# Sample attention stage: ring-reload waits on the sync engine, the transpose of the running maximum, and a small extra GpSimd instruction ahead of the probability copies

A Trainium2 kernel in raw Bass, reviewed for correctness before it was run.

## The reference

~~~python
import math
import jax, jax.numpy as jnp
from jax import lax
import numpy as np
D_MODEL = 1024
BATCH = 1
SEQ = 1024
DEPTH = 1
DEC_BATCH = 8
DEC_SEQ = 8
PAST_LEN = 4096
PAGE_SIZE = 128
N_META = 16
N_HEADS = 8
QK_NOPE = 64
QK_ROPE = 32
QK_HEAD = QK_NOPE + QK_ROPE
V_HEAD = D_MODEL // N_HEADS
Q_LORA = 3 * D_MODEL // 8
KV_LORA = D_MODEL // 4
POOL_WIDTH = D_MODEL // 2
POOL_WINDOWS = (2, 4, 8, 16)
POOL_GROUPS = len(POOL_WINDOWS)
POOL_GROUP_WIDTH = POOL_WIDTH // POOL_GROUPS
POOL_GROUP_OUT = D_MODEL // POOL_GROUPS
POOL_STATE = max(POOL_WINDOWS) - 1
D_FF = 4 * D_MODEL
ROPE_BASE = 10000.0
EPS = 1e-6
Q_BLOCK = 128
SCALE = QK_HEAD ** -0.5
IN_WIDTHS = (POOL_WIDTH, Q_LORA, KV_LORA, QK_ROPE, 2 * D_MODEL)
D_IN = sum(IN_WIDTHS)
IN_SPLITS = tuple(int(s) for s in np.cumsum(IN_WIDTHS)[:-1])
kernel_name = "hybrid_pool_mla_decoder_step"
def rms_norm(x, g):
    xf = x.astype(jnp.float32)
    y = xf * lax.rsqrt(jnp.mean(xf * xf, axis=-1, keepdims=True) + EPS)
    return (y * g.astype(jnp.float32)).astype(x.dtype)
def head_gain(g_nope, g_rope_pair):
    return jnp.concatenate([g_nope, g_rope_pair, g_rope_pair])
def rope_tables(pos):
    inv = ROPE_BASE ** (-jnp.arange(0, QK_ROPE, 2, dtype=jnp.float32) / QK_ROPE)
    ang = pos.astype(jnp.float32)[:, None] * inv[None, :]
    cos = jnp.concatenate([jnp.cos(ang), jnp.cos(ang)], axis=-1)
    sin = jnp.concatenate([jnp.sin(ang), jnp.sin(ang)], axis=-1)
    return cos, sin
def apply_rope(x, cos, sin):
    xf = x.astype(jnp.float32)
    x1, x2 = xf[..., :QK_ROPE // 2], xf[..., QK_ROPE // 2:]
    rot = jnp.concatenate([-x2, x1], axis=-1)
    return (xf * cos + rot * sin).astype(x.dtype)
def mixer_inputs(xn, pos, w_in, g_q_lat, w_uq, g_kv_lat, g_qn_nope, g_qn_rope):
    proj = xn @ w_in
    u_pool, q_lat, c_kv, k_r, gate_logits = jnp.split(proj, IN_SPLITS, axis=-1)
    cos, sin = rope_tables(pos)
    q = rms_norm(q_lat, g_q_lat) @ w_uq
    q = q.reshape(*xn.shape[:-1], N_HEADS, QK_HEAD)
    q = jnp.concatenate([q[..., :QK_NOPE], apply_rope(q[..., QK_NOPE:], cos[:, None, :], sin[:, None, :])], axis=-1)
    q = rms_norm(q, head_gain(g_qn_nope, g_qn_rope))
    c_kv = rms_norm(c_kv, g_kv_lat)
    k_r = apply_rope(k_r, cos, sin)
    return u_pool, q, c_kv, k_r, gate_logits
def mla_keys(c_kv, k_r, w_uk, g_kn_nope, g_kn_rope):
    k_nope = jnp.einsum('...tr,rhd->...thd', c_kv, w_uk)
    k_rope = jnp.broadcast_to(k_r[..., None, :], k_nope.shape[:-1] + (QK_ROPE,))
    k = jnp.concatenate([k_nope, k_rope], axis=-1)
    return rms_norm(k, head_gain(g_kn_nope, g_kn_rope))
def prompt_attention(q, c_kv, k_r, w_uk, w_uv, g_kn_nope, g_kn_rope):
    B, T = q.shape[0], q.shape[1]
    k = mla_keys(c_kv, k_r, w_uk, g_kn_nope, g_kn_rope)
    v = jnp.einsum('btr,rhv->bthv', c_kv, w_uv)
    n_blk = -(-T // Q_BLOCK)
    pad = n_blk * Q_BLOCK - T
    qb = jnp.pad(q, ((0, 0), (0, pad), (0, 0), (0, 0)))
    qb = qb.reshape(B, n_blk, Q_BLOCK, N_HEADS, QK_HEAD).transpose(1, 0, 2, 3, 4)
    k_pos = jnp.arange(T)
    def block(args):
        qi, blk = args
        q_pos = blk * Q_BLOCK + jnp.arange(Q_BLOCK)
        s = jnp.einsum('bqhd,bkhd->bhqk', qi, k, preferred_element_type=jnp.float32) * SCALE
        s = jnp.where(k_pos[None, :] <= q_pos[:, None], s, -jnp.inf)
        p = jax.nn.softmax(s, axis=-1).astype(v.dtype)
        return jnp.einsum('bhqk,bkhv->bqhv', p, v)
    o = lax.map(block, (qb, jnp.arange(n_blk)))
    o = o.transpose(1, 0, 2, 3, 4).reshape(B, n_blk * Q_BLOCK, N_HEADS * V_HEAD)
    return o[:, :T]
def sample_attention(q, c_new, kr_new, cache_kv_latent, cache_k_rope, page_table,
                     w_uk, w_uv, g_kn_nope, g_kn_rope):
    past = page_table.shape[1] * PAGE_SIZE
    S = q.shape[1]
    k_pos = jnp.arange(past + S)
    q_pos = past + jnp.arange(S)
    mask = k_pos[None, :] <= q_pos[:, None]
    def one_seq(args):
        pt, qi, ci, kri = args
        c_all = jnp.concatenate([cache_kv_latent[pt].reshape(past, KV_LORA).astype(ci.dtype), ci], axis=0)
        kr_all = jnp.concatenate([cache_k_rope[pt].reshape(past, QK_ROPE).astype(kri.dtype), kri], axis=0)
        k = mla_keys(c_all, kr_all, w_uk, g_kn_nope, g_kn_rope)
        s = jnp.einsum('qhd,khd->hqk', qi, k, preferred_element_type=jnp.float32) * SCALE
        s = jnp.where(mask[None], s, -jnp.inf)
        p = jax.nn.softmax(s, axis=-1).astype(c_all.dtype)
        ctx = jnp.einsum('hqk,kr->qhr', p, c_all)
        return jnp.einsum('qhr,rhv->qhv', ctx, w_uv).reshape(S, N_HEADS * V_HEAD)
    return lax.map(one_seq, (page_table, q, c_new, kr_new))
def pool_mixer(u, prefix, pos, w_pool_map, pool_scale):
    B, T = u.shape[0], u.shape[1]
    full = jnp.concatenate([prefix, u], axis=1).astype(jnp.float32)
    cs = jnp.concatenate([jnp.zeros((B, 1, POOL_WIDTH), jnp.float32), jnp.cumsum(full, axis=1)], axis=1)
    start = POOL_STATE + 1
    means = []
    for g, w in enumerate(POOL_WINDOWS):
        c0, c1 = g * POOL_GROUP_WIDTH, (g + 1) * POOL_GROUP_WIDTH
        win = cs[:, start:start + T, c0:c1] - cs[:, start - w:start - w + T, c0:c1]
        cnt = jnp.minimum(w, pos + 1).astype(jnp.float32)[None, :, None]
        means.append(win / cnt)
    d = (jnp.concatenate(means, axis=-1) - u.astype(jnp.float32)).astype(u.dtype)
    d = d.reshape(B, T, POOL_GROUPS, POOL_GROUP_WIDTH)
    out = jnp.einsum('btgc,gcd->btgd', d, w_pool_map).reshape(B, T, D_MODEL)
    return out * pool_scale
def merge_and_mlp(x, pool_out, attn_out, gate_logits, w_o, g_mlp, w_ff1, w_ff2):
    g = jax.nn.sigmoid(gate_logits.astype(jnp.float32)).astype(x.dtype)
    g_pool, g_att = g[..., :D_MODEL], g[..., D_MODEL:]
    h = x + (g_pool * pool_out + g_att * attn_out) @ w_o
    z = jax.nn.relu(rms_norm(h, g_mlp) @ w_ff1)
    return h + (z * z) @ w_ff2
def setup_inputs(seed: int = 0) -> dict:
    key = jax.random.key(seed)
    ks = jax.random.split(key, 26)
    n_pages = PAST_LEN // PAGE_SIZE
    n_used = DEC_BATCH * n_pages
    n_phys = n_used + n_used // 4
    f32 = jnp.float32
    def nrm(k, shape, scale):
        return jax.random.normal(k, shape, f32) * scale
    def gain(k, n):
        return 1.0 + 0.1 * jax.random.normal(k, (n,), f32)
    page_table = jax.random.permutation(ks[5], n_phys)[:n_used].reshape(DEC_BATCH, n_pages).astype(jnp.int32)
    return {
        "x_prompt": nrm(ks[0], (BATCH, SEQ, D_MODEL), 1.0),
        "x_sample": nrm(ks[1], (DEC_BATCH, DEC_SEQ, D_MODEL), 1.0),
        "cache_kv_latent": nrm(ks[2], (n_phys, PAGE_SIZE, KV_LORA), 1.0),
        "cache_k_rope": nrm(ks[3], (n_phys, PAGE_SIZE, QK_ROPE), 1.0),
        "state_pool": nrm(ks[4], (DEC_BATCH, POOL_STATE, POOL_WIDTH), 1.0),
        "page_table": page_table,
        "meta_tokens": nrm(ks[6], (N_META, D_MODEL), 1.0),
        "g_attn": gain(ks[7], D_MODEL),
        "w_in": nrm(ks[8], (D_MODEL, D_IN), D_MODEL ** -0.5),
        "g_q_lat": gain(ks[9], Q_LORA),
        "w_uq": nrm(ks[10], (Q_LORA, N_HEADS * QK_HEAD), Q_LORA ** -0.5),
        "g_kv_lat": gain(ks[11], KV_LORA),
        "g_qn_nope": gain(ks[12], QK_NOPE),
        "g_qn_rope": gain(ks[13], QK_ROPE // 2),
        "w_uk": nrm(ks[14], (KV_LORA, N_HEADS, QK_NOPE), KV_LORA ** -0.5),
        "g_kn_nope": gain(ks[15], QK_NOPE),
        "g_kn_rope": gain(ks[16], QK_ROPE // 2),
        "w_uv": nrm(ks[17], (KV_LORA, N_HEADS, V_HEAD), KV_LORA ** -0.5),
        "w_pool_map": nrm(ks[18], (POOL_GROUPS, POOL_GROUP_WIDTH, POOL_GROUP_OUT), POOL_GROUP_WIDTH ** -0.5),
        "pool_scale": gain(ks[19], D_MODEL),
        "w_o": nrm(ks[20], (D_MODEL, D_MODEL), D_MODEL ** -0.5),
        "g_mlp": gain(ks[21], D_MODEL),
        "w_ff1": nrm(ks[22], (D_MODEL, D_FF), D_MODEL ** -0.5),
        "w_ff2": nrm(ks[23], (D_FF, D_MODEL), D_FF ** -0.5),
    }
def reference(x_prompt, x_sample, cache_kv_latent, cache_k_rope, state_pool, page_table,
              meta_tokens, g_attn, w_in, g_q_lat, w_uq, g_kv_lat, g_qn_nope, g_qn_rope,
              w_uk, g_kn_nope, g_kn_rope, w_uv, w_pool_map, pool_scale, w_o, g_mlp, w_ff1, w_ff2):
    B = x_prompt.shape[0]
    meta = jnp.broadcast_to(meta_tokens.astype(x_prompt.dtype)[None], (B, N_META, D_MODEL))
    xp = jnp.concatenate([meta, x_prompt], axis=1)
    T = xp.shape[1]
    pos_p = jnp.arange(T)
    xn_p = rms_norm(xp, g_attn)
    u_p, q_p, c_p, kr_p, gl_p = mixer_inputs(xn_p, pos_p, w_in, g_q_lat, w_uq, g_kv_lat, g_qn_nope, g_qn_rope)
    pool_p = pool_mixer(u_p, jnp.zeros((B, POOL_STATE, POOL_WIDTH), u_p.dtype), pos_p, w_pool_map, pool_scale)
    att_p = prompt_attention(q_p, c_p, kr_p, w_uk, w_uv, g_kn_nope, g_kn_rope)
    y_full = merge_and_mlp(xp, pool_p, att_p, gl_p, w_o, g_mlp, w_ff1, w_ff2)
    y_prompt = y_full[:, N_META:]
    pool_state_prompt = u_p[:, T - POOL_STATE:]
    past = page_table.shape[1] * PAGE_SIZE
    S = x_sample.shape[1]
    pos_s = past + jnp.arange(S)
    xn_s = rms_norm(x_sample, g_attn)
    u_s, q_s, c_s, kr_s, gl_s = mixer_inputs(xn_s, pos_s, w_in, g_q_lat, w_uq, g_kv_lat, g_qn_nope, g_qn_rope)
    prefix = state_pool.astype(u_s.dtype)
    pool_s = pool_mixer(u_s, prefix, pos_s, w_pool_map, pool_scale)
    att_s = sample_attention(q_s, c_s, kr_s, cache_kv_latent, cache_k_rope, page_table,
                             w_uk, w_uv, g_kn_nope, g_kn_rope)
    y_sample = merge_and_mlp(x_sample, pool_s, att_s, gl_s, w_o, g_mlp, w_ff1, w_ff2)
    pool_state_sample = jnp.concatenate([prefix, u_s], axis=1)[:, -POOL_STATE:]
    return (y_prompt, y_sample, c_p, kr_p, pool_state_prompt, c_s, kr_s, pool_state_sample)
_drawn_inputs = setup_inputs
def setup_inputs(seed=0):
    import zlib
    import numpy as np
    out = dict(_drawn_inputs(seed))
    spreads = {}
    factors = {'cache_kv_latent': 4.093,
     'cache_k_rope': 7.526,
     'g_q_lat': 8.0,
     'g_qn_nope': 8.0,
     'g_qn_rope': 8.0,
     'g_kn_nope': 8.0,
     'g_kn_rope': 8.0}
    for name, (base, spread) in spreads.items():
        noise = np.random.default_rng([zlib.crc32(name.encode()), seed]).standard_normal(out[name].shape)
        drawn = base * np.exp(spread * noise) if base else spread * noise
        out[name] = __import__('jax').numpy.asarray(drawn.astype(out[name].dtype))
    for name, factor in factors.items():
        out[name] = (out[name] * factor).astype(out[name].dtype)
    return out
~~~

## The kernel before

This version passed the check below.

Parts that the change does not touch are left out, as marked.

~~~python
from contextlib import ExitStack
import numpy as np
import concourse.bass as bass
from concourse import mybir
from concourse.alu_op_type import AluOpType as ALU
ACT = mybir.ActivationFunctionType
F32 = mybir.dt.float32
F32R = mybir.dt.float32r
I32 = mybir.dt.int32
AX = mybir.AxisListType
RMAX = bass.bass_isa.ReduceOp.max
P = 128
D = 1024
KD = D // P
SEQ = 1024
META = 16
TP = SEQ + META
NSEQ = 8
NNEW = 8
TS = NSEQ * NNEW
H = 8
NOPE = 64
ROPE = 32
QK = NOPE + ROPE
QL = 384
KV = 256
LAT = QL + KV + ROPE
POOL = 512
VH = 128
FF = 4096
PAST = 4096
PAGE = 128
NPAGE = PAST // PAGE
GP = 4
NG = NSEQ * NPAGE // GP
GS = NPAGE // GP
RING = 2 * GS
LAG = GS + 4
WINDOWS = (2, 4, 8, 16)
STATE = 15
SCALE = float(QK) ** -0.5
EPS = 1e-6
NEG = -1e30
TOK = SEQ + TS
TOKM = TOK + META
FB = 256
INNER_ROPE_TILES = 10
# ... lines 48 to 57 left out
def allocator(nc, ctx):
    def sb(name, shape, dt=F32):
        return ctx.enter_context(nc.sbuf_tensor(name, list(shape), dt))
    def sem(name):
        return nc.alloc_semaphore(name)
# ... lines 63 to 76 left out
def load_constants(nc, A, C):
    with ExitStack() as ctx:
# ... lines 79 to 97 left out
        @block.gpsimd
        def _(pool):
            nc.gpsimd.memset(C["ident"][:], 0.0).then_inc(zeroed, 1)
            pool.wait_ge(zeroed, 1)
            nc.gpsimd.affine_select(out=C["ident"][:], in_=C["ident"][:], compare_op=ALU.not_equal, fill=1.0,
                                    base=0, pattern=[[-1, P]], channel_multiplier=1)
# ... lines 104 to 110 left out
def front(nc, A, C, ps, tag, tiles, wlh, wll, w_uq, w_uk, w_ukh, w_ukl, cTh, cTl, qT, kT, qk, ckr, wraw):
    N = len(tiles)
    NP = min(2, N)
    WR = wraw.shape[1]
    with ExitStack() as ctx:
# ... lines 116 to 158 left out
        @block.gpsimd
        def _(pool):
            for i, (_s, r, _t, _c, _q, c_out, kr_out) in enumerate(tiles):
                pool.wait_ge(s["ropek"], i + 1)
                pool.dma_start(c_out, ckr[0:r, i % 2, 0:KV]).then_inc(out_done[i % 2], 16)
                pool.dma_start(kr_out, ckr[0:r, i % 2, KV:KV + ROPE]).then_inc(out_done[i % 2], 16)
            for j in range(2):
                if N > j:
                    pool.wait_ge(out_done[j], 32 * ((N - j + 1) // 2))
        @block.scalar
        def _(act):
# ... lines 170 to 252 left out
        def _(dve):
            def rope_of(tt, r):
                return C["rope"][0:r, 64 * tt:64 * tt + 32], C["rope"][0:r, 64 * tt + 32:64 * tt + 64]
            for g in range(-1, N + 2):
                i = g + 1
                if i < N:
                    r = tiles[i][1]
                    dve.wait_ge(s["ssx"], i + 1)
                    nc.vector.tensor_scalar(st[0:r, i, 1:2], st[0:r, i, 0:1], 1.0 / D, EPS, ALU.mult, ALU.add).then_inc(s["vx"], 1)
                i = g - 2
                if 0 <= i < N:
# ... lines 264 to 267 left out
                    b32 = lambda ap, w, r=r: ap.unsqueeze(1).broadcast_to([r, H, w])
                    nc.vector.tensor_tensor(rt[0:r, 0], q_rope, b32(cos, ROPE), ALU.mult).then_inc(s["ropet"], 1)
                    nc.vector.tensor_tensor(rt[0:r, 1, :, 0:16], q_rope[:, :, 16:32], b32(sin[:, 0:16], 16),
                                            ALU.mult).then_inc(s["ropet"], 1)
                    nc.vector.tensor_tensor(rt[0:r, 1, :, 16:32], q_rope[:, :, 0:16], b32(sin[:, 16:32], 16),
                                            ALU.mult).then_inc(s["ropet"], 1)
                    dve.wait_ge(s["ropet"], 3 * i + 3)
                    nc.vector.tensor_tensor(q_rope, rt[0:r, 0], rt[0:r, 1], ALU.add).then_inc(s["roped"], 1)
                    nc.vector.tensor_copy(qk[0:r, par, 1, :, NOPE:QK], b32(ckr[0:r, i % 2, KV:KV + ROPE], ROPE)).then_inc(s["roped"], 1)
                i = g + 1
                if i < N:
# ... lines 279 to 283 left out
                    nc.vector.scalar_tensor_tensor(out=xn[0:r, :], in0=x[0:r, i % 2, :], scalar=st[0:r, i, 9:10],
                                                   in1=C["g_attn"][0:r, :], op0=ALU.mult, op1=ALU.mult).then_inc(s["xnd"], 1)
                i = g - 2
                if 0 <= i < N:
                    r, par = tiles[i][1], i % NP
                    S = lambda a, b, i=i, r=r: st[0:r, i, a:b]
# ... lines 290 to 292 left out
                    dve.wait_ge(s["ssh"], i + 1)
                    nc.vector.tensor_scalar(S(32, 48), S(16, 32), 1.0 / QK, EPS, ALU.mult, ALU.add).then_inc(s["vh"], 1)
                    dve.wait_ge(s["sh"], i + 1)
                    nc.vector.reciprocal(S(64, 80), S(48, 64)).then_inc(s["rh"], 1)
                    dve.wait_ge(s["rh"], i + 1)
                    allh = qk[0:r, par].rearrange("p a h d -> p (a h) d")
                    nc.vector.tensor_tensor(allh, allh, S(64, 80).unsqueeze(2).broadcast_to([r, 2 * H, QK]),
                                            ALU.mult).then_inc(s["norm"], 1)
                i = g
                if 0 <= i < N:
                    r = tiles[i][1]
                    dve.wait_ge(s["ss2"], 2 * i + 2)
                    nc.vector.tensor_scalar(st[0:r, i, 5:6], st[0:r, i, 3:4], 1.0 / QL, EPS, ALU.mult, ALU.add).then_inc(s["v2"], 1)
                    nc.vector.tensor_scalar(st[0:r, i, 6:7], st[0:r, i, 4:5], 1.0 / KV, EPS, ALU.mult, ALU.add).then_inc(s["v2"], 1)
                i = g + 1
                if i < N:
# ... lines 309 to 321 left out
                if 0 <= i < N:
# ... lines 323 to 329 left out
                    nc.vector.scalar_tensor_tensor(out=qln[0:r, :], in0=lat[0:r, 0:QL], scalar=st[0:r, i, 10:11],
                                                   in1=C["g_ql"][0:r, :], op0=ALU.mult, op1=ALU.mult).then_inc(s["latn"], 1)
                    nc.vector.scalar_tensor_tensor(out=ckr[0:r, i % 2, 0:KV], in0=lat[0:r, QL:QL + KV], scalar=st[0:r, i, 11:12],
                                                   in1=C["g_kv"][0:r, :], op0=ALU.mult, op1=ALU.mult).then_inc(s["latn"], 1)
                    kr = lat[0:r, QL + KV:LAT]
                    nc.vector.tensor_tensor(krt[0:r, 0, :], kr, cos, ALU.mult).then_inc(s["latn"], 1)
                    nc.vector.tensor_tensor(krt[0:r, 1, 0:16], kr[:, 16:32], sin[:, 0:16], ALU.mult).then_inc(s["latn"], 1)
                    nc.vector.tensor_tensor(krt[0:r, 1, 16:32], kr[:, 0:16], sin[:, 16:32], ALU.mult).then_inc(s["latn"], 1)
                    dve.wait_ge(s["latn"], 5 * i + 5)
                    nc.vector.tensor_tensor(ckr[0:r, i % 2, KV:KV + ROPE], krt[0:r, 0, :], krt[0:r, 1, :],
# ... lines 340 to 432 left out
def sample_prepare(nc, C, ps, B):
    with ExitStack() as ctx:
# ... lines 435 to 446 left out
        @block.gpsimd
        def _(pool):
            nc.gpsimd.memset(mask[:], 0.0).then_inc(zeroed, 1)
            nc.gpsimd.memset(f32(B["qrz"][:]), 0.0).then_inc(zeroed, 1)
            pool.wait_ge(zeroed, 2)
            nc.gpsimd.affine_select(out=mask[:], in_=mask[:], compare_op=ALU.is_ge, fill=NEG, base=0,
                                    pattern=[[0, H], [1, NNEW]], channel_multiplier=-1).then_inc(masked, 1)
# ... lines 454 to 458 left out
        def _(dve):
            nc.vector.memset(B["c_new"][:], 0.0).then_inc(z2, 1)
            nc.vector.memset(B["s_new"][:], NEG).then_inc(z2, 1)
            nc.vector.tensor_tensor(B["fold"][:], C["ident"][:, 0:H * NNEW], C["ident"][:, H * NNEW:P], ALU.add).then_inc(z2, 1)
            dve.wait_ge(z2, 1)
            nc.vector.memset(B["c_new"][:, :, KV:KV + 1], 1.0).then_inc(z2, 1)
            dve.wait_ge(qrh_c, 1)
            for b in range(NSEQ):
                per_seq = lambda ap: ap.rearrange("p (h q) -> p h q", h=H)
                nc.vector.scalar_tensor_tensor(out=per_seq(qrl[:, b, :]),
                                               in0=ps[0:ROPE, 7, :].rearrange("p (h b q) -> p b h q", h=H, b=NSEQ)[:, b],
                                               scalar=C["gqk_rope"][:, 0:1], in1=per_seq(f32(qrh[:, b, :])),
                                               op0=ALU.mult, op1=ALU.subtract).then_inc(qrl_c, 1)
            for j in range(4):
                dve.wait_ge(wt_p, j + 1)
# ... lines 474 to 510 left out
        def _(pe):
# ... lines 512 to 527 left out
            for b in range(NSEQ):
                for h in range(H):
                    new = slice(NNEW * b, NNEW * (b + 1))
                    last = nc.tensor.matmul(ps[0:NNEW, 6, (b * H + h) * NNEW:(b * H + h + 1) * NNEW],
                                            B["kT"][:, h, new], B["qT"][:, h, new], start=True, stop=True)
            last.then_inc(new_p, 1)
def sample_attention(nc, A, C, ps, B):
    HQ = H * NNEW
    HALF = H // 2 * NOPE
    NP = 4
    parts = [slice(2 * GP * i, 2 * GP * (i + 1)) for i in range(NP)]
    with ExitStack() as ctx:
        sb, sem = stage_allocator(nc, ctx)
        c_ring, kr_ring = sb("c_ring", [P, RING, GP, KV]), sb("kr_ring", [P, GS, GP, ROPE])
        cTh = sb("cTh", [P, 2, 2, GP * PAGE], F32R)
        cTl = sb("cTl", [P, 2, 2, GP * PAGE], F32R)
        krTh = sb("krTh", [P, 2, PAGE], F32R)
        krTl = sb("krTl", [P, 2, PAGE], F32R)
        sq = sb("sq", [P, 2, H * NOPE])
        krsq = sb("krsq", [P, 2, GP, ROPE])
        krss = sb("krss", [P, 2, GP])
        ss = sb("ss", [P, 2, GP * H])
        var = sb("var", [P, 2, GP * H])
        sd = sb("sd", [P, 2, GP * H])
        rinv = sb("rinv", [P, 2, GP * H])
        prob = sb("prob", [P, 2, NPAGE + 1, HQ])
        rope = C["g_attn"][:, 0:2 * GP * HQ].rearrange("p (a n) -> p a n", a=2)
        summed = C["g_attn"][:, 2 * GP * HQ:4 * GP * HQ].rearrange("p (a n) -> p a n", a=2)
        most = sb("most", [P, GP, HQ])
        lmax = sb("lmax", [P, 2, HQ])
        gmax = sb("gmax", [P, 2, HQ])
        top = sb("top", [HQ, 1])
        diag = sb("diag", [HQ, HQ])
        ones = sb("ones", [HQ, P])
        eps = sb("eps", [P, 1])
        rden = sb("rden", [HQ, NSEQ])
        ch, cl = sb("ch", [P, 2, GP, KV + 2], F32R), sb("cl", [P, 2, GP, KV + 2], F32R)
        craw = sb("craw", [P, KV + 1])
        prob_hl = sb("prob_hl", [P, NPAGE, 2, HQ], F32R)
        group_in = [sem(f"group_in{k}") for k in range(RING)]
        S = {k: sem("sa_" + k) for k in (
            "transposed", "hi", "lo", "krt", "krhi", "krlo", "q", "kn", "sq", "ssq", "rope", "ropec", "summed", "krsq", "krss",
            "var", "sd", "rinv", "scaled", "most", "newcopied", "pair", "lmax", "turned", "top", "diag", "spread", "gmax",
            "shifted", "exp", "prob_hi", "prob_lo", "const", "c_hi", "c_lo", "ctx", "ctx_copied", "folded", "rden", "ctxn")}
        block = ctx.enter_context(nc.Block())
        cache, krope = A["cache_kv_latent"], A["cache_k_rope"]
        n_phys = cache.shape[0]
        def kn_bank(j):
            return 3 + 2 * (j % 2)
        @block.sync
        def _(sp):
            def load(k, g):
                for j in range(GP):
                    page = nc.sync.value_load(C["pages"][0:1, bass.ds(g * GP + j, 1)], min_val=0, max_val=n_phys - 1)
                    sp.dma_start(c_ring[:, k, j, :], cache[bass.ds(page, 1), :, :].rearrange("a p n -> p (a n)")
                                 ).then_inc(group_in[k], 16)
                    sp.dma_start(kr_ring[:, k % GS, j, :], krope[bass.ds(page, 1), :, :].rearrange("a p n -> p (a n)")
                                 ).then_inc(group_in[k], 16)
            for k in range(RING):
                if k >= GS:
                    sp.wait_ge(S["krt"], k - GS + 1)
                    sp.wait_ge(S["krsq"], k - GS + 1)
                load(k, k)
            with sp.Fori(1, NG // RING) as lap:
                for k in range(RING):
                    sp.wait_ge(S["ctx"], lap * RING + (k - RING + 1))
                    sp.wait_ge(S["krt"], lap * RING + (k - GS + 1))
                    sp.wait_ge(S["krsq"], lap * RING + (k - GS + 1))
                    load(k, lap * RING + k)
        def steps(emit):
            def program(eng):
                if emit is pe_step:
                    eng.wait_ge(S["const"], 4)
                for g in range(RING):
                    emit(eng, g, g, 0, lambda x, g=g: 0 <= g - x, True)
                with eng.Fori(1, NG // RING) as lap:
                    for k in range(RING):
                        emit(eng, k, lap * RING + k, lap, lambda x: True, True)
                for g in range(NG, NG + LAG + 1):
                    emit(eng, g % RING, g, g // RING, lambda x, g=g: g - x < NG, False)
            return program
        def last_of(k, back, valid):
            return (k - back) % GS == GS - 1 and valid(back)
        def seq_of(lap, k, back):
            return lap * 2 + (k - back) // GS
        def pe_step(pe, k, g, lap, valid, loading):
            p1 = (k - 1) % 2
            def context():
                kc = (k - LAG) % RING
                par, gi = kc // GS, kc % GS
                if gi % 2 == 0:
                    pe.wait_ge(S["prob_lo"], seq_of(lap, k, LAG) * NP + (gi // 2 + 1))
# ... lines 620 to 640 left out
            def page(j):
# ... lines 642 to 645 left out
                if valid(2) or j >= 2:
                    pe.wait_ge(S["summed"], 4 * g + (j - 5))
                par = ((k - 1) % RING) // GS
                keys = slice(j * P, (j + 1) * P)
                a, b = ps[:, kn_bank(j), 0:HALF + HQ], ps[:, kn_bank(j) + 1, 0:HALF]
# ... lines 651 to 657 left out
            if loading:
                pe.wait_ge(group_in[k], (lap + 1) * 16 * 2 * GP)
                if valid(1):
                    pe.wait_ge(S["lo"], 2 * g)
                if last_of(k, 4, valid):
                    pe.wait_ge(S["gmax"], seq_of(lap, k, 4) + 1)
                for j in range(GP):
                    for rc in range(2):
                        last = nc.tensor.transpose(ps[:, rc, j * P:(j + 1) * P], c_ring[:, k, j, rc * P:(rc + 1) * P], C["ident"][:])
                last.then_inc(S["transposed"], 1)
            if last_of(k, LAG + 1, valid):
                pe.wait_ge(S["ctx_copied"], seq_of(lap, k, LAG + 1) + 1)
                nc.tensor.matmul(ps[0:HQ, 7, 0:KV + 1], B["fold"][:], craw[:], start=True, stop=True).then_inc(S["folded"], 1)
            if valid(1):
                page(0)
            if loading:
                if valid(1):
                    pe.wait_ge(S["ropec"], g)
                nc.tensor.transpose(ps[:, 2, 0:P], kr_ring[:, k % GS, :, :].rearrange("p a b -> p (a b)"),
                                    C["ident"][:]).then_inc(S["krt"], 1)
            if maximum:
                pe.wait_ge(S["lmax"], seq_of(lap, k, 3) + 1)
                if loading:
                    pe.wait_ge(S["lo"], 2 * g + 2)
                nc.tensor.transpose(ps[0:HQ, 0, 0:P], lmax[:, (k - 3) % RING // GS, :], C["ident"][:]).then_inc(S["turned"], 1)
            if valid(1):
                page(1)
            if valid(LAG):
                context()
            if valid(1):
                page(2)
            if loading:
                b = seq_of(lap, k, 0)
                pe.wait_ge(S["krlo"], g + 1)
                qrz = B["qrz"][:].rearrange("p b s j n -> p (b s j n)")
                hi, lo = (qrz[:, bass.ds((b * 2 + part) * GP * HQ, GP * HQ)] for part in range(2))
                three_pass(nc, ps[:, 2, P:P + GP * HQ], krTh[:, k % 2, :], krTl[:, k % 2, :], hi, lo, True, True
                           ).then_inc(S["rope"], 1)
            if maximum:
                pe.wait_ge(S["diag"], seq_of(lap, k, 3) + 1)
                nc.tensor.matmul(ps[:, 1, 0:HQ], ones[:], diag[:], start=True, stop=True).then_inc(S["spread"], 1)
            if valid(1):
                page(3)
        def act_step(act, k, g, lap, valid, loading):
            def squares(j):
                if not valid(1):
                    return
                act.wait_ge(S["kn"], 4 * g + (j - 3))
                if valid(2) or j >= 2:
# ... lines 707 to 710 left out
            def exponential(i):
                if not exponentials:
                    return
                b = seq_of(lap, k, 4)
                piece = prob[:, ((k - 4) % RING) // GS, slice(parts[i].start, parts[i].stop + (i == NP - 1)), :]
                act.wait_ge(S["shifted"], b * NP + (i + 1))
                nc.scalar.activation(piece, piece, ACT.Exp).then_inc(S["exp"], 1)
# ... lines 718 to 724 left out
            if valid(2):
# ... lines 726 to 728 left out
                nc.scalar.activation(sd[:, k % 2, :], var[:, k % 2, :], ACT.Sqrt, scale=1.0 / QK,
                                     bias=eps[:, 0:1]).then_inc(S["sd"], 1)
            if loading:
                act.wait_ge(S["krt"], g + 1)
                if valid(2):
                    act.wait_ge(S["rope"], g - 1)
# ... lines 735 to 750 left out
            if last_of(k, 3, valid):
                b = seq_of(lap, k, 3)
                act.wait_ge(S["spread"], b + 1)
                nc.scalar.activation(gmax[:, (k - 3) % RING // GS, :], ps[:, 1, 0:HQ], ACT.Copy).then_inc(S["gmax"], 1)
            exponential(2)
            exponential(3)
        def dve_step(dve, k, g, lap, valid, loading):
# ... lines 758 to 786 left out
            if last_of(k, LAG + 1, valid):
# ... lines 788 to 791 left out
                nc.vector.tensor_scalar(B["c_new"][0:HQ].rearrange("p b n -> p (b n)")[:, bass.ds(b * (KV + 1), KV)],
                                        ps[0:HQ, 7, 0:KV], rden[:, bass.ds(b, 1)], None, ALU.mult).then_inc(S["ctxn"], 1)
            scores_and_norms(0)
            if valid(2):
# ... lines 796 to 804 left out
            if last_of(k, 3, valid):
                b = seq_of(lap, k, 3)
                dve.wait_ge(S["turned"], b + 1)
                nc.vector.tensor_reduce(top[:], ps[0:HQ, 0, 0:P], AX.X, ALU.max).then_inc(S["top"], 1)
                dve.wait_ge(S["top"], b + 1)
                nc.vector.tensor_scalar(diag[:], C["ident"][0:HQ, 0:HQ], top[:, 0:1], None, ALU.mult).then_inc(S["diag"], 1)
            scores_and_norms(2)
            if valid(2):
# ... lines 813 to 819 left out
                if gi == 0 and valid(2 + GS):
                    dve.wait_ge(S["pair"], b * 2)
                    dve.wait_ge(S["lmax"], b)
                nc.vector.tensor_tensor(most[:], scores if gi == 0 else most[:], scores, ALU.max).then_inc(S["most"], 1)
                if gi == GS - 1:
# ... lines 825 to 827 left out
                    nc.vector.tensor_tensor(most[:, 0, :], most[:, 0, :], most[:, 1, :], ALU.max).then_inc(S["pair"], 1)
                    dve.wait_ge(S["pair"], b * 2 + 2)
                    nc.vector.tensor_tensor(lmax[:, par, :], most[:, 0, :],
                                            B["s_new"][:].rearrange("p b n -> p (b n)")[:, bass.ds(b * HQ, HQ)],
                                            ALU.max).then_inc(S["lmax"], 1)
            scores_and_norms(3)
            if valid(1):
                dve.wait_ge(S["krsq"], g)
                nc.vector.tensor_reduce(krss[:, p1, :], krsq[:, p1, :, :], AX.X, ALU.add).then_inc(S["krss"], 1)
                dve.wait_ge(S["krss"], g)
                dve.wait_ge(S["ssq"], 4 * g)
                nc.vector.tensor_tensor(var[:, p1, :].rearrange("p (t h) -> p t h", h=H),
                                        ss[:, p1, :].rearrange("p (t h) -> p t h", h=H),
                                        krss[:, p1, :].unsqueeze(2).broadcast_to([P, GP, H]), ALU.add).then_inc(S["var"], 1)
            if last_of(k, LAG, valid):
                dve.wait_ge(S["ctx"], g + (1 - LAG))
                nc.vector.tensor_copy(craw[:], ps[:, 7, 0:KV + 1]).then_inc(S["ctx_copied"], 1)
        def pool_step(pool, k, g, lap, valid, loading):
            if last_of(k, 5, valid):
                b = seq_of(lap, k, 5)
                if valid(5 + GS):
                    pool.wait_ge(S["ctx"], g - (4 + GS))
                for i in range(NP):
                    pool.wait_ge(S["exp"], b * NP + (i + 1))
                    nc.gpsimd.tensor_copy(prob_hl[:, parts[i], 0, :], prob[:, ((k - 5) % RING) // GS, parts[i], :]
                                          ).then_inc(S["prob_hi"], 1)
            if loading:
                pool.wait_ge(group_in[k], (lap + 1) * 16 * 2 * GP)
                if valid(2):
                    pool.wait_ge(S["krss"], g - 1)
                keys = kr_ring[:, k % GS, :, :]
                nc.gpsimd.tensor_tensor(krsq[:, k % 2, :, :], keys, keys, ALU.mult).then_inc(S["krsq"], 1)
            if valid(2):
                kk = (k - 2) % RING
                par, gi = kk // GS, kk % GS
                pool.wait_ge(S["rinv"], g - 1)
                pool.wait_ge(S["summed"], 4 * g - 4)
                if valid(2 + RING):
                    pool.wait_ge(S["ctx"], g - (RING + 1 - max(0, 2 - k)))
                scores = prob[:, par, GP * gi:GP * (gi + 1), :]
                nc.gpsimd.tensor_tensor(
                    scores.rearrange("p t (h q) -> p (t h) q", h=H),
                    summed[:, k % 2, :].rearrange("p (n q) -> p n q", q=NNEW),
                    rinv[:, k % 2, :].unsqueeze(2).broadcast_to([P, GP * H, NNEW]), ALU.mult).then_inc(S["scaled"], 1)
                if gi == GS - 1:
                    nc.gpsimd.tensor_copy(prob[:, par, NPAGE, :],
                                          B["s_new"][:].rearrange("p b n -> p (b n)")[:, bass.ds(seq_of(lap, k, 2) * HQ, HQ)]
                                          ).then_inc(S["newcopied"], 1)
            if last_of(k, 4, valid):
                b = seq_of(lap, k, 4)
                par = ((k - 4) % RING) // GS
                pool.wait_ge(S["gmax"], b + 1)
                pool.wait_ge(S["newcopied"], b + 1)
                for i in range(NP):
                    span = slice(parts[i].start, parts[i].stop + (i == NP - 1))
                    piece = prob[:, par, span, :]
                    nc.gpsimd.tensor_tensor(piece, piece,
                                            gmax[:, par, :].unsqueeze(1).broadcast_to([P, span.stop - span.start, HQ]),
                                            ALU.subtract).then_inc(S["shifted"], 1)
            if valid(LAG - 1):
                pool.wait_ge(S["c_hi"], g + (2 - LAG))
                nc.gpsimd.tensor_tensor(cl[:, (k - LAG + 1) % 2, :, 0:KV], c_ring[:, (k - LAG + 1) % RING, :, :],
                                        f32(ch[:, (k - LAG + 1) % 2, :, 0:KV]), ALU.subtract).then_inc(S["c_lo"], 1)
        block.tensor(steps(pe_step))
        @block.scalar
        def _(act):
            act.wait_ge(S["const"], 5)
            steps(act_step)(act)
        @block.vector
        def _(dve):
            nc.vector.memset(ones[:], 1.0).then_inc(S["const"], 1)
            for j, (t, a, b, value) in enumerate(((ch, KV, KV + 1, 1.0), (ch, KV + 1, KV + 2, 0.0), (cl, KV, KV + 2, 0.0))):
                nc.vector.memset(f32(t[:, :, :, a:b]), value).then_inc(S["const"], 1)
            nc.vector.memset(eps[:], EPS).then_inc(S["const"], 1)
            steps(dve_step)(dve)
        block.gpsimd(steps(pool_step))
def sample_values(nc, A, C, ps, B, w_uv, oT8):
    with ExitStack() as ctx:
        sb, sem = stage_allocator(nc, ctx)
        ctxT = sb("ctxT", [P, 2, NSEQ, H, NNEW])
        uv_in, gain_in, tp, tc, op = sem("sv_uv"), sem("sv_gain"), sem("sv_tp"), sem("sv_tc"), sem("sv_op")
        block = ctx.enter_context(nc.Block())
        @block.sync
        def _(sp):
            sp.dma_start(w_uv[:], A["w_uv"].rearrange("(k p) h d -> p k (h d)", p=P)).then_inc(uv_in, 16)
            sp.dma_start(C["g_attn"][:], row(A["g_attn"]).broadcast_to([P, D])).then_inc(gain_in, 16)
            sp.wait_ge(gain_in, 16)
        @block.tensor
        def _(pe):
            for rc in range(2):
                for b in range(NSEQ):
                    last = nc.tensor.transpose(ps[:, rc, b * TS:(b + 1) * TS], B["c_new"][0:TS, b, rc * P:(rc + 1) * P],
                                               C["ident"][0:TS, 0:TS])
                last.then_inc(tp, 1)
            pe.wait_ge(tc, 2)
            pe.wait_ge(uv_in, 16)
            for h in range(H):
                for rc in range(2):
                    last = nc.tensor.matmul(ps[:, 2, h * TS:(h + 1) * TS], w_uv[:, rc, h * VH:(h + 1) * VH],
                                            ctxT[:, rc, :, h, :], start=rc == 0, stop=rc == 1)
# ... lines 928 to 935 left out
def prompt_attention(nc, A, C, ps, cTh, cTl, kT, oT):
    NK = TP // P + 1
    QC = 512
    NT = QC // P
# ... lines 940 to 973 left out
    N = len(items)
# ... lines 975 to 980 left out
    with ExitStack() as ctx:
# ... lines 982 to 994 left out
        S = {k: sem("pa_" + k) for k in ("late0", "late", "const", "w_hi", "w_lo", "qk_hi", "k_lo", "q_lo", "scores", "max",
# ... lines 996 to 1010 left out
        def scores_of(t, like=None):
# ... lines 1012 to 1016 left out
            return like[:, 0:n] if like is not None else flat[:, base:base + n]
        def turned(n):
            kind, u, kt = items[n]
            if kind == "value":
# ... lines 1021 to 1023 left out
        @block.gpsimd
        def _(pool):
            def low(h, k):
                src, hi, lo = sources(h)[k]
                pool.wait_ge(S["qk_hi"], 2 * h + k + 1)
                nc.gpsimd.tensor_tensor(lo[:, h % 2, :], src, f32(hi[:, h % 2, :]),
                                        ALU.subtract).then_inc(S["k_lo" if k else "q_lo"], 1)
            nc.gpsimd.memset(late[:], 0.0).then_inc(S["late0"], 1)
            pool.wait_ge(S["late0"], 1)
            nc.gpsimd.affine_select(out=late[:], in_=late[:], compare_op=ALU.is_ge, fill=NEG, base=0,
                                    pattern=[[1, P]], channel_multiplier=-1).then_inc(S["late"], 1)
            low(0, 0)
            for n in range(N):
# ... lines 1037 to 1039 left out
                if s is not None:
                    row = row_of(s % (2 * NT))[:, 0:seen[s % (2 * NT)]]
                    pool.wait_ge(S["rden"], s + 1)
                    nc.gpsimd.tensor_scalar(row, row, rden[:, s % NT:s % NT + 1], 1.0, ALU.mult,
                                            ALU.mult).then_inc(S["scaled"], 1)
        @block.sync
        def _(sp):
# ... lines 1047 to 1097 left out
        def _(dve):
            for t in range(SEQ // P):
                if wide[t] > seen[t]:
                    nc.vector.memset(row_of(t)[:, seen[t]:wide[t]], 0.0).then_inc(S["const"], 1)
            nc.vector.tensor_copy(ident_r[:], C["ident"][:]).then_inc(S["const"], 1)
            dve.wait_ge(S["late"], 1)
            nc.vector.tensor_copy(late_r[:], late[:]).then_inc(S["const"], 1)
            src, hi, lo = sources(0)[1]
            dve.wait_ge(S["qk_hi"], 2)
# ... lines 1107 to 1111 left out
            for n in range(N):
# ... lines 1113 to 1119 left out
                if s is not None:
                    t = s % (2 * NT)
                    dve.wait_ge(S["scores"], s + 1)
                    nc.vector.tensor_reduce(ntop[:, s % NT:s % NT + 1], scores_of(t), AX.XY if 512 < seen[t] <= 1024 else AX.X,
                                            ALU.max, negate=True).then_inc(S["max"], 1)
                kind, p, i = items[n]
                r, a, b = turned(n)
# ... lines 1127 to 1136 left out
        def _(pe):
            def score(s):
# ... lines 1139 to 1154 left out
                last.then_inc(S["scores"], 1)
            pe.wait_ge(S["const"], SEQ // P - 1 + 2)
            for n in range(N + 2):
                if n < N:
# ... lines 1159 to 1192 left out
def norm_transpose(nc, C, ps, tag, tiles, gain, load_gain, dst_h, dst_l, ahead):
    N = len(tiles)
    with ExitStack() as ctx:
# ... lines 1196 to 1202 left out
        S = {k: sem(f"{tag}_{k}") for k in ("ss", "var", "sd", "r", "xn", "tp", "hi", "lo")}
# ... lines 1204 to 1246 left out
        def _(dve):
            if load_gain is not None:
                dve.wait_ge(g_in, 16)
            for i in range(-1, N + 1):
                if 0 <= i < N:
# ... lines 1252 to 1257 left out
                    nc.vector.scalar_tensor_tensor(out=xn[0:r, i % 2, :], in0=src(i)[0:r, :], scalar=st[0:r, i, 3:4],
                                                   in1=gain[0:r, :], op0=ALU.mult, op1=ALU.mult).then_inc(S["xn"], 1)
                if i + 1 < N:
                    r = tiles[i + 1][2]
# ... lines 1262 to 1290 left out
def merge_pieces(A, sb):
    M = {"raw": sb("m_raw", [P, 2, KD, P]), "wpm": sb("wpm", [P, 4, 256]), "pscale": sb("pscale", [P, 8]),
# ... lines 1293 to 1299 left out
def merge(nc, A, C, ps, xh, xl, oT, y, M):
    NB = 3
    groups_m = [(368 * i, 368 * (i + 1)) for i in range(3)]
    groups = [(0, 368), (368, 736), (736, TOK)]
    with ExitStack() as ctx:
# ... lines 1305 to 1316 left out
        S = {k: sem("m_" + k) for k in ("wh", "wl", "proj", "up", "uc", "prevp", "prevc", "pool_d", "chain", "sig",
# ... lines 1318 to 1321 left out
        NCH = len(cols)
# ... lines 1323 to 1334 left out
        def _(pe):
# ... lines 1336 to 1339 left out
            def project(c):
# ... lines 1341 to 1353 left out
                last.then_inc(S["proj"], 1)
            def pool(j):
                for b, (lo, hi) in enumerate(groups):
                    i = 3 * j + b
                    if i >= 2:
                        pe.wait_ge(S["gp"], i - 1)
                    nc.tensor.matmul(ps[:, 6 + i % 2, 0:hi - lo], wpm[:, j // 2, (j % 2) * P:(j % 2 + 1) * P],
                                     dT[:, j // 2, lo:hi], start=True, stop=True).then_inc(S["poolp"], 1)
            for c in range(6):
                project(c)
# ... lines 1364 to 1415 left out
        def _(dve):
# ... lines 1417 to 1424 left out
            def window(u, t, lo, out, g, shape):
# ... lines 1426 to 1432 left out
                nc.vector.scalar_tensor_tensor(out=out, in0=cut(src, lo, n), scalar=1.0 / w, in1=cut(u, lo, n),
                                               op0=ALU.mult, op1=ALU.subtract).then_inc(S["pool_d"], 1)
            split(0)
            split(1)
# ... lines 1437 to 1449 left out
            for j in range(KD):
                if 6 + 2 * j < NCH:
                    split(6 + 2 * j)
                for b, (lo, hi) in enumerate(groups):
# ... lines 1454 to 1456 left out
                    nc.vector.scalar_tensor_tensor(out=gate[:, 0, lo:hi], in0=ps[:, 6 + i % 2, 0:hi - lo],
                                                   scalar=pscale[:, j:j + 1], in1=gate[:, 0, lo:hi],
                                                   op0=ALU.mult, op1=ALU.mult).then_inc(S["gp"], 1)
                dve.wait_ge(S["sig"], 2 * j + 2)
                nc.vector.tensor_tensor(oT[:, j, :], oT[:, j, :], gate[:, 1, :], ALU.mult).then_inc(S["ga"], 1)
                dve.wait_ge(S["ga"], 2 * j + 1)
                dve.wait_ge(S["gp"], 3 * j + 3)
# ... lines 1464 to 1466 left out
def output_projection(nc, A, ps, m, h, x_into_h):
    tiles = [(t, P) for t in range(8)] + [(8, TS)]
    with ExitStack() as ctx:
# ... lines 1470 to 1477 left out
        S = {k: sem("o_" + k) for k in ("mh", "ml", "wh", "wl", "p", "h")}
# ... lines 1479 to 1488 left out
        @block.gpsimd
        def _(pool):
            nc.gpsimd.memset(h[8][TS:P, :], 0.0)
            pool.wait_ge(S["ml"], KD)
            for dst, src in x_into_h:
                pool.dma_start(dst, src).then_inc(x_in, 16)
        @block.scalar
        def _(act):
# ... lines 1497 to 1541 left out
def mlp(nc, A, ps, xh, xl, h, raw, results):
    NF = FF // FB
    NGR = 3
    LAP = 2 * NGR
# ... lines 1546 to 1548 left out
    with ExitStack() as ctx:
# ... lines 1550 to 1561 left out
        S = {k: sem("f_" + k) for k in ("w1h", "w1l", "w2h", "w2l", "p1", "relu", "z", "zh", "side", "zl", "p2", "y")}
# ... lines 1563 to 1565 left out
        NS = NF * NGR
        @block.sync
        def _(sp):
# ... lines 1569 to 1582 left out
            sp.wait_ge(stored, 16 * len(results))
        def steps(emit):
            def program(eng):
                for t in range(LAP):
# ... lines 1587 to 1658 left out
        def dve_step(dve, k, t, lap, valid, more):
# ... lines 1660 to 1665 left out
            if valid(2):
                n, par = (k - 2) % NGR, k % 2
                w = width[n]
                for a in range(2):
                    dve.wait_ge(S["relu"], 2 * t + (a - 3))
                    nc.vector.tensor_tensor(z[:, a, 0:w], z[:, a, 0:w], z[:, a, 0:w], ALU.mult).then_inc(S["z"], 1)
                for a in range(2):
                    dve.wait_ge(S["zh"], 2 * t + (a - 3))
# ... lines 1674 to 1696 left out
def program(nc, A, y):
    with ExitStack() as whole:
        sb, _sem = allocator(nc, whole)
        ps = whole.enter_context(nc.psum_tensor("ps", [P, 8, 512], F32))
        C = {
# ... lines 1702 to 1709 left out
        with ExitStack() as ctx:
            sb, _sem = allocator(nc, ctx)
            B = {
# ... lines 1713 to 1734 left out
            with nc.sbuf_tensor("s_w_uv", [P, 2, D], F32) as w_uv:
# ... lines 1736 to 1784 left out
_INS = ["x_prompt", "x_sample", "cache_kv_latent", "cache_k_rope", "state_pool", "page_table", "meta_tokens", "g_attn",
        "w_in", "g_q_lat", "w_uq", "g_kv_lat", "g_qn_nope", "g_qn_rope", "w_uk", "g_kn_nope", "g_kn_rope", "w_uv",
        "w_pool_map", "pool_scale", "w_o", "g_mlp", "w_ff1", "w_ff2"]
_OUTS = [("y_p", (1, SEQ, D)), ("y_s", (NSEQ, NNEW, D)), ("c_p", (1, TP, KV)), ("kr_p", (1, TP, ROPE)),
         ("state_p", (1, STATE, POOL)), ("c_s", (TS, KV)), ("kr_s", (TS, ROPE)), ("state_s", (NSEQ, STATE, POOL))]
def kernel(**inputs):
# ... lines 1791 to 1794 left out
    for name in _INS:
        a = np.ascontiguousarray(inputs[name])
        arrays["in_" + name] = a
        A[name] = nc.dram_tensor("in_" + name, a.shape, mybir.dt.from_np(a.dtype), kind="ExternalInput").ap()
    table = rope_table()
    arrays["rope_table"] = table
    A["rope_table"] = nc.dram_tensor("rope_table", table.shape, F32, kind="ExternalInput").ap()
    for name, shape in _OUTS:
        y[name] = nc.dram_tensor("out_" + name, shape, F32, kind="ExternalOutput").ap()
# ... lines 1804 to 1810 left out
~~~

## The change

The change trims synchronisation in the paged sample-attention loop. The sync engine no longer waits separately for the two readers of `kr_ring`, because the wait on `ctx` already implies that both have finished. The per-sequence maximum is turned by an ordinary fp32 matmul against the identity instead of transpose mode. A one-element GpSimd multiply into a scratch tile now takes the wait on `exp` ahead of each probability copy, and GpSimd first waits for the constants, since that multiply reads `eps`.

~~~diff
--- before.py
+++ after.py
@@ -559,8 +559,9 @@
         top = sb("top", [HQ, 1])
         diag = sb("diag", [HQ, HQ])
         ones = sb("ones", [HQ, P])
         eps = sb("eps", [P, 1])
+        turn = sb("turn", [1, 1])
         rden = sb("rden", [HQ, NSEQ])
         ch, cl = sb("ch", [P, 2, GP, KV + 2], F32R), sb("cl", [P, 2, GP, KV + 2], F32R)
         craw = sb("craw", [P, KV + 1])
         prob_hl = sb("prob_hl", [P, NPAGE, 2, HQ], F32R)
@@ -590,10 +591,8 @@
                 load(k, k)
             with sp.Fori(1, NG // RING) as lap:
                 for k in range(RING):
                     sp.wait_ge(S["ctx"], lap * RING + (k - RING + 1))
-                    sp.wait_ge(S["krt"], lap * RING + (k - GS + 1))
-                    sp.wait_ge(S["krsq"], lap * RING + (k - GS + 1))
                     load(k, lap * RING + k)
         def steps(emit):
             def program(eng):
                 if emit is pe_step:
@@ -678,9 +677,10 @@
             if maximum:
                 pe.wait_ge(S["lmax"], seq_of(lap, k, 3) + 1)
                 if loading:
                     pe.wait_ge(S["lo"], 2 * g + 2)
-                nc.tensor.transpose(ps[0:HQ, 0, 0:P], lmax[:, (k - 3) % RING // GS, :], C["ident"][:]).then_inc(S["turned"], 1)
+                nc.tensor.matmul(ps[0:HQ, 0, 0:P], lmax[:, (k - 3) % RING // GS, :], C["ident"][:], start=True, stop=True
+                                 ).then_inc(S["turned"], 1)
             if valid(1):
                 page(1)
             if valid(LAG):
                 context()
@@ -848,8 +848,9 @@
                 if valid(5 + GS):
                     pool.wait_ge(S["ctx"], g - (4 + GS))
                 for i in range(NP):
                     pool.wait_ge(S["exp"], b * NP + (i + 1))
+                    nc.gpsimd.tensor_tensor(turn[:], eps[0:1, :], eps[0:1, :], ALU.mult)
                     nc.gpsimd.tensor_copy(prob_hl[:, parts[i], 0, :], prob[:, ((k - 5) % RING) // GS, parts[i], :]
                                           ).then_inc(S["prob_hi"], 1)
             if loading:
                 pool.wait_ge(group_in[k], (lap + 1) * 16 * 2 * GP)
@@ -899,9 +900,12 @@
             for j, (t, a, b, value) in enumerate(((ch, KV, KV + 1, 1.0), (ch, KV + 1, KV + 2, 0.0), (cl, KV, KV + 2, 0.0))):
                 nc.vector.memset(f32(t[:, :, :, a:b]), value).then_inc(S["const"], 1)
             nc.vector.memset(eps[:], EPS).then_inc(S["const"], 1)
             steps(dve_step)(dve)
-        block.gpsimd(steps(pool_step))
+        @block.gpsimd
+        def _(pool):
+            pool.wait_ge(S["const"], 5)
+            steps(pool_step)(pool)
 def sample_values(nc, A, C, ps, B, w_uv, oT8):
     with ExitStack() as ctx:
         sb, sem = stage_allocator(nc, ctx)
         ctxT = sb("ctxT", [P, 2, NSEQ, H, NNEW])
~~~

## The check

The check is the build for the chip, then a run in the instruction-level simulator with its race detector on. The run must end, and the outputs must be finite and agree with the reference within bounds. The ways it can end:

A. it passes
B. a data race: two accesses to the same memory (SBUF, PSUM or DRAM) that nothing orders, a PSUM bank conflict among them
C. a semaphore race: a wait that different increments can meet, or an increment or clear that is not ordered with a wait and can change what the wait sees
D. deadlock or hang: instructions wait on each other for ever, whether the build finds the cycle, the simulator stops, or the run times out
E. NaN or inf turns up in an output or on the way
F. wrong values: finite, but they differ from the reference by more than the check allows
G. a read of memory that was never written or still holds another tile's data, or an access out of bounds
H. the build refuses the kernel: no space, an operand or instruction that the hardware rules do not allow, or a check of the builder such as low-precision accumulation
I. the chip stops the program with an error

## The review, before the run

**Reuse of `kr_ring` after the removed waits.** Constants are GS=8, RING=16, LAG=12, NG=64. `load(k, g)` overwrites slot `g % 8`, last used by group g-8. Its readers are the PE transpose that increments `krt` and the GpSimd square that increments `krsq`.

The remaining wait is `S["ctx"] >= g-15`, so the context of group g-16 is done. PE issues that context in step g-4.
- `krt` of group g-8 is in PE step g-8. In the same step PE waits on `krlo`, which should descend from `krt` through ACT, so the order does not rest on PE program order alone.
- `krsq` of group g-8 is waited for by DVE in step g-7 (`dve.wait_ge(S["krsq"], g)`).
- PE step g-4 runs `page(0)` before `context()`. There it waits for `summed >= 4(g-4)-5 = 4(g-6)+3`, which DVE produces in step g-5, after that krsq wait.
- On the first lap (g=16), `ctx >= 1` comes from PE step 12, while group 8 was read in step 8.

Both removed waits are implied, with at least one step to spare. The prologue keeps its explicit waits, where no context wait exists.

**`group_in[k]` counts.** Eight DMAs of 16 give 128 per lap, against `(lap+1)*16*2*GP`. Increments for group g+16 follow ctx(g) at PE step g+12. By then PE and GpSimd have passed their waits for group g. Safe.

**Matmul in place of transpose.** `lmax[:, par, :]` is [128, 64] and the identity is [128, 128], so the product is [64, 128], which fits `ps[0:HQ, 0, 0:P]`. Everything is fp32, as in the `fold` and `ones` matmuls. Each output is one value times 1 plus zeros. All 128 rows of `lmax` are written and finite, so no NaN can spread.

`start=True` clears written-bits of bank 0 only for the quadrants written (the Trainium skill, "PSUM — Partial Sum Buffer"). Bank 0 holds only finished transposes, already drained by the unchanged wait `S["lo"] >= 2*g+2`. The `turned` count is unchanged.

**`const` on GpSimd.** DVE increments it five times: `ones`, three column memsets, `eps`. The wait for 5 therefore covers the read of `eps[0:1, :]`. DVE does the memsets before any other wait, so no cycle appears. The wrapper matches the existing ACT one.

**`turn`.** This is the place that deserves the least trust. The multiply has no `then_inc` and runs four times per sequence, 32 times in all, always writing the same element. Between writes i and i+1 stand a GpSimd copy and a wait on `exp`. ACT's exponential i+1 follows `shifted`, not `prob_hi` i, so no semaphore orders the two writes; only GpSimd program order does.

Elsewhere the code guards even same-engine pairs: `dve.wait_ge(z2, 1)` before the second memset of `c_new`, and `pool.wait_ge(S["newcopied"], b + 1)`. The latter is a read after write.

The Trainium skill, "GPSIMD Engine Reference", warns about reads of partitions that another core wrote. Here everything is on partition 0, so one core performs all the writes in order, and nobody reads `turn`. Values cannot suffer. The only risk is a detector that also refuses same-engine write-after-write.

The missing increment is harmless for other engines. `output_projection` already has a GpSimd memset without one.

**The copy after the multiply.** `prob_hl` is still behind the same `exp` wait, in order on one engine. `prob_hi` counts are unchanged.

**Space.** This stage holds about 144.5 KiB per partition before the outer tiles, and it borrows `C["g_attn"]` as scratch, so memory looks tight. `turn` needs 4 bytes before any padding; an overflow is possible but unlikely.

**Shapes.** The operands of the multiply are all [1, 1] fp32 in SBUF, in the argument order of the existing `krsq` call.

Chances: A 62%, B 26%, C 2%, D 2%, E 1%, F 2%, G 1%, H 3%, I 1%.

Forecast: A.

## The result

The version failed with a data race.

~~~text
RaceCondition: Single-core race (core 0)
WRITE(turn) without proper synchronization with prior op WRITE(turn) which is Pool instruction #48, but this WRITE is only synchronized with Pool instructions through #44.
Prior Instruction I-9141 :  PL TensorTensor wait:S[sa_exp]>=1 out=[dt.float32@turn_set:[[1, 1], [1, 1]]] in=[dt.float32@eps_set:[[1, 1], [1, 1]], dt.float32@eps_set:[[1, 1], [1, 1]]] op=AluOpType.mult 
Current Instruction I-9144 :  PL TensorTensor wait:S[sa_exp]>=2 out=[dt.float32@turn_set:[[1, 1], [1, 1]]] in=[dt.float32@eps_set:[[1, 1], [1, 1]], dt.float32@eps_set:[[1, 1], [1, 1]]] op=AluOpType.mult 
  Fi
~~~

## The repair

A later version passed the same check. Against the failing version:

~~~diff
--- before.py
+++ after.py
@@ -554,19 +554,19 @@
         rope = C["g_attn"][:, 0:2 * GP * HQ].rearrange("p (a n) -> p a n", a=2)
         summed = C["g_attn"][:, 2 * GP * HQ:4 * GP * HQ].rearrange("p (a n) -> p a n", a=2)
         most = sb("most", [P, GP, HQ])
         lmax = sb("lmax", [P, 2, HQ])
         gmax = sb("gmax", [P, 2, HQ])
         top = sb("top", [HQ, 1])
         diag = sb("diag", [HQ, HQ])
         ones = sb("ones", [HQ, P])
         eps = sb("eps", [P, 1])
-        turn = sb("turn", [1, 1])
+        turn = sb("turn", [1, NP])
         rden = sb("rden", [HQ, NSEQ])
         ch, cl = sb("ch", [P, 2, GP, KV + 2], F32R), sb("cl", [P, 2, GP, KV + 2], F32R)
         craw = sb("craw", [P, KV + 1])
         prob_hl = sb("prob_hl", [P, NPAGE, 2, HQ], F32R)
         group_in = [sem(f"group_in{k}") for k in range(RING)]
         S = {k: sem("sa_" + k) for k in (
             "transposed", "hi", "lo", "krt", "krhi", "krlo", "q", "kn", "sq", "ssq", "rope", "ropec", "summed", "krsq", "krss",
             "var", "sd", "rinv", "scaled", "most", "newcopied", "pair", "lmax", "turned", "top", "diag", "spread", "gmax",
             "shifted", "exp", "prob_hi", "prob_lo", "const", "c_hi", "c_lo", "ctx", "ctx_copied", "folded", "rden", "ctxn")}
@@ -843,19 +843,19 @@
                 dve.wait_ge(S["ctx"], g + (1 - LAG))
                 nc.vector.tensor_copy(craw[:], ps[:, 7, 0:KV + 1]).then_inc(S["ctx_copied"], 1)
         def pool_step(pool, k, g, lap, valid, loading):
             if last_of(k, 5, valid):
                 b = seq_of(lap, k, 5)
                 if valid(5 + GS):
                     pool.wait_ge(S["ctx"], g - (4 + GS))
                 for i in range(NP):
                     pool.wait_ge(S["exp"], b * NP + (i + 1))
-                    nc.gpsimd.tensor_tensor(turn[:], eps[0:1, :], eps[0:1, :], ALU.mult)
+                    nc.gpsimd.tensor_tensor(turn[:, i:i + 1], eps[0:1, :], eps[0:1, :], ALU.mult)
                     nc.gpsimd.tensor_copy(prob_hl[:, parts[i], 0, :], prob[:, ((k - 5) % RING) // GS, parts[i], :]
                                           ).then_inc(S["prob_hi"], 1)
             if loading:
                 pool.wait_ge(group_in[k], (lap + 1) * 16 * 2 * GP)
                 if valid(2):
                     pool.wait_ge(S["krss"], g - 1)
                 keys = kr_ring[:, k % GS, :, :]
                 nc.gpsimd.tensor_tensor(krsq[:, k % 2, :, :], keys, keys, ALU.mult).then_inc(S["krsq"], 1)
             if valid(2):
~~~

## Which parts matter

Each of these was run through the same check:

- only the part of the repair at lines 563 to 563 (from `turn = sb("turn", [1, 1])`) of the failing version: was refused by the build ("AssertionError: tensor_tensor free size mismatch: AP[0] has 4 elements per partition, AP[1] has 1 elements per partition /   line 904, in sample_attention: @block.gpsimd /   line 907, in _: steps(pool_step)(pool)")
- only the part of the repair at lines 852 to 852 (from `nc.gpsimd.tensor_tensor(turn[:], eps[0:1, :], eps[0:1, :], ALU.mult)`) of the failing version: was refused by the build ("IndexError: slice (Some(1), Some(2), None) for dimension 1 is out of range [0, 1] for [1, 1] /   line 904, in sample_attention: @block.gpsimd /   line 907, in _: steps(pool_step)(pool)")

## Why

**The fault.** The line `nc.gpsimd.tensor_tensor(turn[:], eps[0:1, :], eps[0:1, :], ALU.mult)` stands inside `for i in range(NP)`. It writes the one element of `turn = sb("turn", [1, 1])` four times per sequence. It has no `then_inc`, and within a sequence no GpSimd wait between two of the writes depends on the earlier one.

**Which trip.** GS is 8. `last_of(k, 5, valid)` first holds at step 12, because (12-5) % 8 = 7. There `seq_of` gives b = 0, so the waits are `exp >= 1` for i = 0 and `exp >= 2` for i = 1. These are the two waits in the message.

**What the second wait proves.** ACT's second exponential waits for `S["shifted"]` at 2, the second GpSimd subtraction of that sequence. Those subtractions come in step 11, since (11-4) % 8 = 7. From there GpSimd runs, in code order:
- subtraction 2
- subtraction 3
- subtraction 4
- the `c_lo` subtraction, valid at step 11 because LAG-1 = 11
- in step 12, the multiply for i = 0

The multiply is thus four GpSimd instructions after subtraction 2. The message agrees: the prior write is #48, and synchronisation reaches only #44. The copy after the first multiply does increment `prob_hi`, but `exp >= 2` does not depend on that increment. Program order on GpSimd is all that is left, and the checker does not accept it as an order between two writes of the same bytes.

**The repair.** Two lines belong together: `turn = sb("turn", [1, NP])` and `turn[:, i:i + 1]`. Each trip now writes its own element, so the four writes of a sequence no longer overlap.

From one sequence to the next, column i is written again. That pair is ordered by waits already present. The later write waits for `exp` at 4(b+1)+i+1, which needs the subtraction `shifted` 4(b+1)+i+1. That subtraction is issued seven steps after the earlier write: for b = 0, step 19 against step 12. The message's "through #44" shows that synchronisation covers all GpSimd instructions up to the one reached, so the earlier write is included. This removes the conflict rather than hiding it.

**Runs of parts.** Neither line could be tried alone. With only the wider tile, the multiply has four output elements against one input element. With only the column slice, `turn` has no column 1. Both were refused by the build, so those runs show only that the two lines need each other.

**What has no part in it.** The passing version still leaves the `krt` and `krsq` waits out of the lap loop, and keeps the matmul in place of the transpose and `pool.wait_ge(S["const"], 5)`. None of them causes a failure in this check.

**Not settled.** No run shows whether ordering the writes with a wait on `prob_hi` would also pass; that is not run.

## On a chip

Harm on a chip is unlikely. By the Trainium skill, "GPSIMD Engine Reference", one Q7 core serves partition 0 and takes its shares of successive instructions in turn; by the code, every write stores the same product and nothing reads `turn`. No chip run is shown.

## The review in hindsight

The review named the exact place and the exact cause, then chose another letter. It wrote that "no semaphore orders the two writes; only GpSimd program order does", and that the only risk was "a detector that also refuses same-engine write-after-write". It gave B 26% and forecast A.

The wrong step was to let "Values cannot suffer." outweigh the missing order. The sentence itself is true, but it answers whether the result is right. The check also asks whether two accesses to the same memory are ordered, and harmless values do not answer that.

The review had the evidence in hand. It quoted `dve.wait_ge(z2, 1)`, which stands before the second memset of `c_new`: a write after a write on one engine, guarded by a semaphore. The printed kernel shows a similar wait on GpSimd, where `pool.wait_ge(zeroed, 2)` stands between the memset of `mask` and the `affine_select` that reads it and writes it again. A file that pays for such waits suggests that program order alone is not accepted.

The rest was sound. The argument for the dropped ring waits, the matmul and the `const` wait agrees with the passing version, which keeps all three.

## What to carry to other kernels

When a change adds a scratch write inside a loop, look for the wait or explicit drain that orders each write after the one before, even on a single engine such as GpSimd and even if nothing reads the result. Trace the waits and any drain ahead of the later write back to the last instruction of the same engine that they prove finished; off TensorE, if the earlier write comes after that instruction, the pair is unordered for the race detector. One element per trip removes the overlap within a round; check also that a wait orders the next round over the same elements.
